# A change to a kernel

A Trainium2 kernel in raw Bass. Each change is traced through the code before it is run; then its result is given, and at the end why.

## The inputs

From the reference program:

~~~python
D_MODEL = 1024
BATCH = 1
SEQ = 1024
DEPTH = 1
GRID_W = 64
D_MIX = D_MODEL
GDN_WIDTH = D_MIX // 2
NA_WIDTH = D_MIX - GDN_WIDTH
GDN_HEAD_DIM = 128
GDN_HEADS = GDN_WIDTH // GDN_HEAD_DIM
NA_HEAD_DIM = 64
NA_HEADS = NA_WIDTH // NA_HEAD_DIM
CONV_WIDTH = 5
GDN_CHUNK = 64
GDN_CONV_CH = 3 * GDN_WIDTH
NA_WIN_R = 8
NA_WIN_C = 16
NA_QBLK_C = 16
NA_KSPAN_C = NA_QBLK_C + NA_WIN_C
D_FF = 4 * D_MODEL
DEEPNORM_ALPHA = (2 * DEPTH) ** 0.25
DEEPNORM_BETA = (8 * DEPTH) ** -0.25
LN_EPS = 1e-5
RMS_EPS = 1e-6
SPLIT_POINTS = (3 * GDN_WIDTH, 4 * GDN_WIDTH, 4 * GDN_WIDTH + 2 * GDN_HEADS, 4 * GDN_WIDTH + 4 * GDN_HEADS)
D_IN = 4 * GDN_WIDTH + 4 * GDN_HEADS + 3 * NA_WIDTH
_first_inputs = first_inputs
_narrow_inputs = first_inputs
HEAD_DIM = 64
N_HEADS = 8
N_KV_HEADS = 2
GQA_GROUP = N_HEADS // N_KV_HEADS
ATTN_WIDTH = N_HEADS * HEAD_DIM
KV_WIDTH = N_KV_HEADS * HEAD_DIM
CONV_WIDTH_2 = D_MODEL - ATTN_WIDTH
MIX_WIDTH = ATTN_WIDTH + CONV_WIDTH_2
WINDOW = 128
def setup_inputs(seed=0):
    out = dict(first_inputs(seed))
    for name, value in second_inputs(seed + 1).items():
        if name != "x":
            out[name + "_2"] = value
    for name, value in third_inputs(seed + 2).items():
        if name != "x":
            out[name + "_3"] = value
    return out
def setup_inputs(seed=0):
    import zlib
    import numpy as np
    out = dict(_drawn_inputs(seed))
    spreads = {}
    factors = {'meta_tokens_3': 5.038,
     'norm_mix_w_3': 3.19,
     'b_gate_3': 5.749,
     'gla_norm_w_3': 17.429,
     'norm_mlp_w_3': 8.0}
    for name, (base, spread) in spreads.items():
        noise = np.random.default_rng([zlib.crc32(name.encode()), seed]).standard_normal(out[name].shape)
        drawn = base * np.exp(spread * noise) if base else spread * noise
        out[name] = jnp.asarray(drawn.astype(out[name].dtype))
    for name, factor in factors.items():
        out[name] = (out[name] * factor).astype(out[name].dtype)
    return out
~~~

## The kernel

This version passes the check below. Parts that the changes do not touch are left out, as marked.

~~~python
from contextlib import ExitStack
import numpy as np
import concourse.bass as bass
from concourse import mybir
F32 = mybir.dt.float32
F32R = mybir.dt.float32r
I32 = mybir.dt.int32
ALU = mybir.AluOpType
ACT = mybir.ActivationFunctionType
AX = mybir.AxisListType
P = 128
D = 1024
DC = D // P
T = 1024
HALF = 512
# ... lines 16 to 29 left out
GRID = 64
# ... lines 31 to 39 left out
for _name, _w in [
# ... lines 41 to 44 left out
    ("mix_g_3", 8), ("b_gate", 2), ("gla_g", 1), ("conv_w_3", 12), ("mlp_g_3", 8), ("final_g", 8),
    ("eps5", 1), ("eps6", 1), ("zero", 1), ("one", 1),
]:
    PARAMS[_name] = (_n, _w)
    _n += _w
# ... lines 50 to 56 stand in the diff
GDN_LEVELS = 7
def lay_consts():
    i = np.arange(P)
    c = np.zeros((P, NCONST), np.float32)
    by_name = {
        "ident": np.eye(P), "ones": np.ones((P, P)),
        "ones_half": (i[:, None] // 64) == (i[None, :] // 64),
        "fold": (i[:, None] % 64) == np.arange(64)[None, :],
    }
    for name, (first, width) in CONSTS.items():
        c[:, first:first + width] = by_name[name]
# ... lines 68 to 78 left out
def lay_gdn_levels():
    s = np.arange(P)
    out = np.zeros((P, 2, P), np.float32)
    for d in range(2):
        for l in range(GDN_LEVELS):
            b, n = 1 << l, GRID >> l
            first = P - (P >> l)
            out[:, d, first:first + n] = (s[:, None] // (2 * b) == np.arange(n)[None, :]) & (s[:, None] // b % 2 == d)
# ... lines 87 to 92 left out
def build_program(nc, g):
    ctx = ExitStack()
    with ctx:
        base = -(-nc.sbuf_base // 64) * 64
        end = nc.sbuf_usable_end // 64 * 64
        class Region:
            def __init__(self, start, stop):
                self.at, self.stop = start, stop
            def take(self, name, shape, dt=F32):
                size = -(-4 * int(np.prod(shape[1:])) // 32) * 32
                assert self.at + size <= self.stop, (name, self.at + size - self.stop)
                t = nc.alloc_sbuf_tensor_at(name, shape, dt, offset=self.at)
                self.at += size
                return t
        def sem(name):
            return ctx.enter_context(nc.semaphore(name))
# ... lines 109 to 114 stand in the diff
        xT = keep.take("xT", [P, DC, T])
        w_raw, w_lo, w_hi = [], [], []
        for z in range(SLOTS):
            w_lo.append(Region(keep.at, end).take(f"w_lo{z}", [P, UNIT], F32R))
            w_raw.append(keep.take(f"w_raw{z}", [P, UNIT]))
# ... lines 120 to 125 stand in the diff
        ops_end = keep.at
        a_half = (ops_end - arena) // 2
# ... lines 128 to 133 stand in the diff
        h_lo = mlp.take("h_lo", [P, RING, HALF], F32R)
        u_act = mlp.take("u_act", [P, 2, HALF])
        u_sq = mlp.take("u_sq", [P, 2, HALF])
        out_at = mlp.at
        ps = ctx.enter_context(nc.psum_tensor("ps", [P, 8, HALF], F32))
# ... lines 139 to 149 left out
        loaded = sem("loaded")
# ... lines 151 to 157 left out
        class Unit:
            def __init__(self, kind, src=None, half=0, j=0, gr=0, pool="bg", meta=False, gate=None):
                self.kind, self.src, self.half, self.j, self.gr, self.pool = kind, src, half, j, gr, pool
# ... lines 161 to 164 left out
        NV = 4
# ... lines 166 to 201 left out
        def split_dve(dve, u):
            dve.wait_ge(w_hi_done[u.z], u.turn + 1)
            nc.vector.tensor_tensor(w_lo[u.z][:, :], w_raw[u.z][:, :], w_hi[u.z][:, :].bitcast(F32),
                                    ALU.subtract).then_inc(w_split[u.z], 1)
        def passes(z):
            return (w_hi[z], 0), (w_hi[z], 1), (w_lo[z], 0)
        def unit_pe(pe, u):
# ... lines 209 to 231 left out
            if u.kind == "down":
                for k in range(FG // P):
                    if u.j == 0:
                        pe.wait_ge(hid_ready, u.first + k + 1)
# ... lines 236 to 268 left out
        def unit_act(act, u):
# ... lines 270 to 279 left out
            if u.kind == "up":
                s = u.chunk % 2
                unit_done(act, u)
                bias = param("b1", 4 * u.gr + u.j) if u.bias else 0.0
                nc.scalar.activation(u_act[:, s, :], ps[:, u.bank, :], ACT.Relu, bias=bias).then_inc(bank_free(u), 1)
# ... lines 285 to 289 left out
        def unit_dve(dve, u):
# ... lines 291 to 299 left out
            if u in last_down:
                for c in range(2):
# ... lines 302 to 305 left out
                    one = tokens(u.half)[:, 2 * u.j + c, :]
                    nc.vector.tensor_tensor(one, one, ps[:, u.bank + c, :], ALU.add).then_inc(bank_free(u) if c else tail_added, 1)
# ... lines 308 to 310 left out
            if u.kind == "down":
                unit_done(dve, u)
                two = tokens(u.half)[:, 2 * u.j:2 * u.j + 2, :]
                nc.vector.tensor_tensor(two, two, ps[:, u.bank:u.bank + 2, :], ALU.add).then_inc(bank_free(u), 1)
            if u.kind == "out":
# ... lines 316 to 318 left out
                one = xT[:, u.j, u.half * HALF:(u.half + 1) * HALF]
                nc.vector.tensor_tensor(one, one, ps[:, u.bank, :], ALU.add).then_inc(bank_free(u), 1)
# ... lines 321 to 330 left out
        def mix_split_dve(dve, h, src, turn, chunks):
            for c in chunks:
                dve.wait_ge(mix_hi[h], DC * turn + c + 1)
                nc.vector.tensor_tensor(a[:, h, 1, c, META:W], src[:, c, :], a[:, h, 0, c, META:W].bitcast(F32),
                                        ALU.subtract).then_inc(mix_ready[h], 1)
        def mix_gate(turn):
            return lambda pe, h, k: pe.wait_ge(mix_ready[h], DC * turn + k + 1)
        n_names = ["pre", "sum", "cen", "sq", "rs", "scaled", "hi", "split"]
        n_sem = [{name: sem(f"n_{name}{h}") for name in n_names} for h in range(2)]
        n_count = [{name: 0 for name in n_names} for h in range(2)]
        class Norm:
            def __init__(self, half, gamma, beta=None, eps="eps6", split=True, res=None, after=None, chained=False, scratch=None, first=False):
                self.half, self.gamma, self.beta, self.eps, self.split, self.res = half, gamma, beta, eps, split, res
                self.after, self.chained, self.x = after, chained, tokens(half)
                self.q = mixh if scratch is None else scratch
                self.rs = self.q[:, DC - 1, :]
# ... lines 347 to 353 stand in the diff
            def wait(self, eng, name, n):
                eng.wait_ge(self.s[name], self.at[name] + n)
# ... lines 356 to 362 stand in the diff
            m.wait(act, "rs", 1)
            nc.scalar.activation(m.rs, m.rs, ACT.Exp, scale=-0.5).then_inc(m.s["rs"], 1)
        def square_act(m, i):
            nc.scalar.activation(m.q[:, 4 * i:4 * i + 4, :], m.x[:, 4 * i:4 * i + 4, :], ACT.Square).then_inc(m.s["sq"], 1)
        def hi_act(act, m, c, src, bias):
            m.wait(act, "scaled", c + 1)
            if bias is None:
                nc.scalar.activation(a[:, m.half, 0, c, META:W], src, ACT.Copy).then_inc(m.s["hi"], 1)
            else:
                nc.scalar.activation(a[:, m.half, 0, c, META:W], src, ACT.Identity, bias=bias).then_inc(m.s["hi"], 1)
        def fold_dve(m):
            nc.vector.tensor_tensor(m.q[:, 0:4, :], m.q[:, 0:4, :], m.q[:, 4:8, :], ALU.add).then_inc(m.s["pre"], 1)
        def fold_on_dve(dve, m, n):
# ... lines 376 to 393 stand in the diff
        def ln_act(act, m):
            yield
            yield
            m.wait(act, "cen", 1)
# ... lines 398 to 404 left out
            for part in range(2):
                for c in range(4 * part, 4 * part + 4):
                    if m.split:
                        hi_act(act, m, c, m.x[:, c, :], param(m.beta, c))
                    else:
                        m.wait(act, "scaled", c + 1)
                        nc.scalar.activation(m.x[:, c, :], m.x[:, c, :], ACT.Identity, bias=param(m.beta, c)).then_inc(m.s["hi"], 1)
                yield
            yield
        def ln_dve(dve, m):
            m.start(dve)
            nc.vector.tensor_tensor(m.q[:, 0:4, :], m.x[:, 0:4, :], m.x[:, 4:8, :], ALU.add).then_inc(m.s["pre"], 1)
            fold_on_dve(dve, m, 1)
            yield
            m.wait(dve, "sum", 1)
            for i in range(2):
                part = m.x[:, 4 * i:4 * i + 4, :]
                nc.vector.scalar_tensor_tensor(part, ps[:, m.bank, :].unsqueeze(1).to_broadcast([P, 4, HALF]), -1.0 / D, part,
                                               op0=ALU.mult, op1=ALU.add).then_inc(m.s["cen"], 1)
            yield
# ... lines 425 to 431 stand in the diff
                x = m.x[:, c, :]
                m.wait(dve, "hi", c + 1)
                nc.vector.scalar_tensor_tensor(a[:, m.half, 1, c, META:W], x, param(m.beta, c), a[:, m.half, 0, c, META:W].bitcast(F32),
                                               op0=ALU.add, op1=ALU.subtract).then_inc(m.s["split"], 1)
# ... lines 436 to 449 left out
                    low(c)
            yield
        RMS_PARTS = [(0, 3), (3, 6), (6, 8)]
        def rms_pe(pe, m):
# ... lines 454 to 460 stand in the diff
        def rms_act(act, m):
            m.start(act)
            square_act(m, 0)
            yield
# ... lines 465 to 473 left out
        def rms_dve(dve, m):
# ... lines 475 to 478 left out
            fold_on_dve(dve, m, 1)
            yield
            yield
            def low(c):
                m.wait(dve, "hi", c + 1)
                nc.vector.tensor_tensor(a[:, m.half, 1, c, META:W], m.q[:, c % 6, :], a[:, m.half, 0, c, META:W].bitcast(F32),
                                        ALU.subtract).then_inc(m.s["split"], 1)
# ... lines 486 to 503 left out
        def last_pe(pe, m):
            for _ in range(3):
                yield
            m.wait(pe, "pre", 3)
# ... lines 508 to 510 left out
                last = nc.tensor.matmul(ps[:, m.bank, :], const("ones"), m.q[:, c, :], start=(i == 0), stop=(i == 2))
            last.then_inc(m.s["sum"], 1)
            yield
        def last_act(act, m):
            for j in range(3):
# ... lines 516 to 519 left out
                for c in range(2 * j, min(2 * j + 2, POOL_TILES)):
                    nc.scalar.activation(m.x[:, c, :], m.x[:, c, :], ACT.Copy, scale=param(m.gamma, c)).then_inc(tail_gamma[0], 1)
# ... lines 522 to 528 left out
            m.wait(act, "sum", 1)
            nc.scalar.activation(u_act[:, 0, :], ps[:, m.bank, :], ACT.Ln, bias=param(m.eps), scale=1.0 / D).then_inc(m.s["rs"], 1)
            m.wait(act, "rs", 1)
            nc.scalar.activation(u_act[:, 1, :], u_act[:, 0, :], ACT.Exp, scale=-0.5).then_inc(m.s["rs"], 1)
            nc.scalar.activation(ps[:, m.bank + 1, :], u_act[:, 0, :], ACT.Exp, scale=-0.5).then_inc(m.s["rs"], 1)
            yield
        def last_fold_dve(dve, m):
            m.wait(dve, "pre", 2)
            nc.vector.tensor_tensor(m.q[:, 0, :], m.q[:, 0, :], m.q[:, 1, :], ALU.add).then_inc(m.s["pre"], 1)
        def last_dve(dve, m):
            yield
            for j in (1, 2):
                m.wait(dve, "sq", j + 1)
                if j == 2:
                    m.wait(dve, "pre", 1)
                nc.vector.tensor_tensor(m.q[:, 0:2, :], m.q[:, 0:2, :], m.q[:, 2 * j:2 * j + 2, :], ALU.add).then_inc(m.s["pre"], 1)
# ... lines 545 to 571 left out
        main = Region(mix_end, end)
# ... lines 573 to 579 left out
        staged_at = main.at
        staged = main.take("staged", [P, T])
        n_zq = [Region(staged_at + 2048 * i, end).take(f"n_zq{i}", [P, NP, P]) for i in range(2)]
        main_tail = Region(staged_at + 4096, end)
        o_part = Region(ops_end, mix_end)
# ... lines 585 to 587 left out
        g_sqh = Region(ops_end, mix_end).take("g_sqh", [P, T], F32R)
        g_sql = Region(ops_end + 4 * T, mix_end).take("g_sql", [P, T], F32R)
        first_rows = Region(ops_end + 8 * T, mix_end)
        g_row0 = [first_rows.take(f"g_row0{d}", [P, GH, P]) for d in range(2)]
        g_dec0 = [Region(ops_end + (4 + 2 * d) * T, mix_end).take(f"g_dec0{d}", [P, GH, P]) for d in range(2)]
        g_qk0 = [Region(ops_end + (12 + 2 * d) * T, mix_end).take(f"g_qk0{d}", [P, GH, P]) for d in range(2)]
        xs = Region(x_at, x_at + 4 * DC * T)
# ... lines 595 to 601 stand in the diff
        n_mask = xs2.take("n_mask", [P, GRID])
        G_LOG, G_CUM, G_TOT, G_BETA, G_NEGDEC, G_KDEC, G_LAST, G_TMP = range(8)
        G_CUMB, G_NCUM = G_TOT, G_TMP
        def gate(i):
            return g_gates[:, i].rearrange("p d c h -> p (d c h)")
        x_res = [sem(f"x_res{h}") for h in range(2)]
        g_names = ["tap", "silu", "sq", "sum", "ln", "rs", "norm", "tr", "vt"]
        g_split = sem("g_split")
        gp = {name: sem(f"gp_{name}") for name in g_names}
        g_pads, gg_in, gg_tr, gg, gg_act, gg_sum = (sem(name) for name in ["g_pads", "gg_in", "gg_tr", "gg", "gg_act", "gg_sum"])
        tail_gamma = (gg_tr, 2)
        stored, nb_in, nb_rows, nb_done = sem("stored"), sem("nb_in"), sem("nb_rows"), sem("nb_done")
        nv_pe, nv_act = sem("nv_pe"), sem("nv_act")
        def ab1_act(act, u):
            nc.scalar.activation(g_ab[:, :], ps[0:16, u.bank:u.bank + 2, :].rearrange("p b n -> p (b n)"), ACT.Copy)\
# ... lines 617 to 623 stand in the diff
                act.wait_ge(gp["tap"], NT * u.j)
            nc.scalar.activation(g_raw[:, 2:T + 2], banks(u.bank), ACT.Copy).then_inc(bank_free(u), 1)
        def store1_act(act, u):
            if u.nth:
                act.wait_ge(stored, 16 * u.nth)
# ... lines 629 to 638 left out
        def nv1_pe(pe, u):
# ... lines 640 to 645 left out
            end = u.j == NV - 1
            for at, b in enumerate(NV_LAST if end else range(TC)):
                t0 = META + P * (b % HB)
                for k in range(2):
                    for i, (w, low) in enumerate(passes(u.z)):
                        last = nc.tensor.matmul(ps[:, b, :], a[:, b // HB, low, 2 * u.j + k, t0:t0 + P], w[:, k * HALF:(k + 1) * HALF],
                                                start=(u.j == 0 and k == 0 and i == 0), stop=(end and k == 1 and i == 2))
                if end and at < TC - 1:
                    last.then_inc(nv_pe, 1)
                if end and at == 3:
                    pe.wait_ge(nv_act, NV_LAST.index(gbank(0, 2)) + 1)
                    keys_keys(pe, 0, 0)
                if end and at == 5:
# ... lines 659 to 661 left out
        def nv1_act(act):
            for at, b in enumerate(NV_LAST):
                if at < TC - 1:
                    act.wait_ge(nv_pe, at + 1)
# ... lines 666 to 677 left out
        def conv1_dve(dve, i):
# ... lines 679 to 684 left out
            for tap in range(NT):
# ... lines 686 to 688 left out
                else:
                    dve.wait_ge(gp["tap"], NT * i + tap)
                    ins = nc.vector.scalar_tensor_tensor(out[:, :], g_raw[:, tap:tap + T], w, out[:, :], op0=ALU.mult, op1=ALU.add)
                ins.then_inc(gp["tap"], 1)
        def heads_dve(dve):
            for step in range(3 * GH + 3):
                if step < 3 * GH:
                    conv1_dve(dve, step)
                h, t = (step - 3) // 3, (step - 3) % 3
                if step >= 3 and t < 2:
                    dve.wait_ge(gp["sq"], 2 * h + t + 1)
                    nc.vector.tensor_tensor(g_sql[:, :], g_sq[:, :], g_sqh[:, :].bitcast(F32), ALU.subtract).then_inc(g_split, 1)
                h, t = (step - 4) // 3, (step - 4) % 3
                if step >= 4 and t < 2:
# ... lines 703 to 707 left out
        def square1_act(act, h, j):
            n = 2 * h + j
            if n:
                act.wait_ge(gp["sum"], n)
# ... lines 712 to 714 left out
        def rstd1_act(act, h, j):
            n = 2 * h + j
            act.wait_ge(gp["sum"], n + 1)
            if h:
                act.wait_ge(gp["norm"], n - 1)
            nc.scalar.activation(g_rs[j][:, :], banks(4), ACT.Ln, bias=param("eps6")).then_inc(gp["ln"], 1)
            act.wait_ge(gp["ln"], n + 1)
            nc.scalar.activation(g_rs[j][:, :], g_rs[j][:, :], ACT.Exp, scale=-0.5).then_inc(gp["rs"], 1)
        def heads_act(act):
            for step in range(3 * GH + 3):
                h, t = (step - 3) // 3, (step - 3) % 3
# ... lines 726 to 733 stand in the diff
                        nc.scalar.activation(g_act[h % 2][j][:, :], g_act[h % 2][j][:, :], ACT.Silu).then_inc(gp["silu"], 1)
                    act.preload_act_table_set(LOG_EXP)
                    square1_act(act, h, 0)
                if t == 1:
# ... lines 738 to 744 left out
        def heads_pe(pe):
            for step in range(3 * GH + 3):
                h, t = (step - 3) // 3, (step - 3) % 3
                if step >= 3 and t:
# ... lines 749 to 752 left out
                    for b in range(2):
                        for i, part in enumerate((g_sqh, g_sql)):
                            last = nc.tensor.matmul(ps[:, 4 + b, :], ones_r[:, :], part[:, b * HALF:(b + 1) * HALF], start=(i == 0), stop=(i == 1))
                    last.then_inc(gp["sum"], 1)
                if step >= 3 and t == 1:
# ... lines 758 to 763 left out
                    for c in range(TC):
                        last = nc.tensor.transpose(banks(6)[:, c * P:(c + 1) * P], g_act[h % 2][2][:, c * P:(c + 1) * P], const("ident"))
# ... lines 766 to 770 left out
        def gates_pe(pe):
# ... lines 772 to 774 left out
                last = nc.tensor.transpose(ps[:, 6, c * 16:(c + 1) * 16], g_ab[:, c * P:(c + 1) * P], const("ident")[0:16, 0:16])
# ... lines 776 to 780 left out
            nc.tensor.matmul(ps[:, 6, 0:64], const("ones"), gate(G_LOG), start=True, stop=True).then_inc(gg_sum, 1)
            yield
            pe.wait_ge(gg, 11)
            nc.tensor.transpose(ps[0:2 * TC * GH, 7, P:2 * P], gate(G_CUM), const("ident")).then_inc(gg_tr, 1)
            yield
        def gates_dve(dve):
            steps = [0]
            def step(ins):
# ... lines 789 to 794 left out
            bias = param("dt_bias", 0, 8).rearrange("p (d h) -> p d h", d=2)
# ... lines 796 to 817 left out
            step(nc.vector.tensor_tensor(gate(G_CUMB), gate(G_CUM), gate(G_TMP), ALU.subtract))
            step(nc.vector.tensor_scalar(gate(G_NCUM), gate(G_CUM), -1.0, None, ALU.mult))
            step(nc.vector.scalar_tensor_tensor(gate(G_NEGDEC), gate(G_NEGDEC), -1.0, gate(G_BETA), op0=ALU.mult, op1=ALU.mult))
# ... lines 821 to 823 left out
            nc.vector.memset(g_raw[:, T + 2:T + 4], 0.0).then_inc(g_pads, 1)
            yield
        def gates_act(act):
# ... lines 827 to 831 left out
            nc.scalar.activation(gate(G_TMP), gate(G_TMP), ACT.Ln, bias=param("one")).then_inc(gg_act, 1)
# ... lines 833 to 844 left out
        def front_pe(pe):
            a_half, b_half = ln_in
            def add(bank, tile, start, stop):
                return nc.tensor.matmul(ps[:, bank, :], const("ones"), tile, start=start, stop=stop)
            def squares(m, bank):
                for i in range(DC // 2):
                    m.wait(pe, "sq", i + 1)
                    for c in (2 * i, 2 * i + 1):
# ... lines 853 to 858 stand in the diff
                last = add(4, a_half.x[:, c, :], c == 0, c == DC - 1)
            last.then_inc(a_half.s["sum"], 1)
            pe.wait_ge(x_in[1][0], 16)
            for c in range(2):
                add(6, b_half.x[:, c, :], c == 0, False)
            squares(a_half, 5)
            for i in range(3):
                b_half.wait(pe, "pre", i + 1)
                last = add(6, b_half.q[:, i, :], False, i == 2)
            last.then_inc(b_half.s["sum"], 1)
# ... lines 869 to 881 left out
                        if h and k == DC - 1:
                            last.then_inc(mm_done[u.z], 1)
        def residual_act(act, m, c):
            m.wait(act, "split", c + 1)
# ... lines 886 to 891 stand in the diff
                    two = slice(2 * i, 2 * i + 2)
                    nc.scalar.activation(m.q[:, two, :], m.x[:, two, :], ACT.Square).then_inc(m.s["sq"], 1)
            def high(m, c):
                hi_act(act, m, c, m.x[:, c, :], param("ln_in_b", c))
            squares(a_half)
            for u in early1:
                split_act(act, u)
            rstd_act(act, a_half, 5, 2)
            squares(b_half)
            for c in range(2):
                high(a_half, c)
# ... lines 903 to 913 left out
        def front_dve(dve):
            a_half, b_half = ln_in
            def centre(m, bank):
                m.wait(dve, "sum", 1)
# ... lines 918 to 921 left out
            def low(m, c):
                m.wait(dve, "hi", c + 1)
                nc.vector.scalar_tensor_tensor(a[:, m.half, 1, c, META:W], m.x[:, c, :], param(m.beta, c), a[:, m.half, 0, c, META:W].bitcast(F32),
                                               op0=ALU.add, op1=ALU.subtract).then_inc(m.s["split"], 1)
            centre(a_half, 4)
            for i in range(3):
                dve.wait_ge(x_in[1][i + 1], 16)
                nc.vector.tensor_tensor(b_half.q[:, i, :], b_half.x[:, 2 * i + 2, :], b_half.x[:, 2 * i + 3, :], ALU.add).then_inc(b_half.s["pre"], 1)
# ... lines 930 to 974 left out
        go = {name: sem(f"go_{name}") for name in ["sq", "sum", "ln", "rs", "norm", "end"]}
# ... lines 976 to 1009 left out
        def quads(d):
            first = GRID * d + 32 * d
# ... lines 1012 to 1015 left out
        def lev_mask(l, d):
            n = GRID >> l
            first = P - (P >> l)
# ... lines 1019 to 1033 left out
        def identity_act(act, d):
            nc.scalar.activation(g_Dt[d][:, :, :], const("ident").unsqueeze(1).to_broadcast([P, GH, P]), ACT.Copy).then_inc(gs["ident"], 1)
        def first_level(dve, n, d):
# ... lines 1037 to 1043 left out
            dve.wait_ge(gs["ident"], once(n, d))
            dve.wait_ge(gs["lev"], level(n, d, 0))
            part = halves(g_Dt[d][:, :, :], 0, 1 - d)
            nc.vector.tensor_tensor(part, part, halves(g_gu[d][:, :, :], 0, 1 - d), ALU.subtract).then_inc(gs["Dt"], 1)
# ... lines 1048 to 1089 left out
                    last = nc.tensor.transpose(pbank(b)[:, h, :], src[:, h, :], const("ident"))
# ... lines 1091 to 1198 left out
        def gdn_dve(dve):
# ... lines 1200 to 1202 left out
            for n, s in gdn_slots():
# ... lines 1204 to 1229 left out
                if 1 <= s <= 12 and s % 2 == 0 and n >= 0:
                    if l == NL - 1:
                        dve.wait_ge(gs["X"], upper(n, 1, l))
                    for d in range(2):
                        dve.wait_ge(gs["X"], upper(n, d, l))
                        for part, pairs in quarters(l) if l < NL - 1 else [(side(d), slice(0, 1))]:
                            block = halves(g_Dt[d][:, :, :], l, 1 - d)[part, :, pairs]
                            ins = nc.vector.tensor_tensor(block, block, halves(pbank(gbank(d, 2)), l, 1 - d)[part, :, pairs], ALU.subtract)
                        ins.then_inc(gs["Dt"], 1)
                if s in (2, 4) and 0 < n < TC:
# ... lines 1240 to 1242 left out
                    for h in range(GH):
                        ins = nc.vector.scalar_tensor_tensor(g_S[d][:, h, :], g_S[d][:, h, :], gcol(G_LAST, m, d, h),
                                                             pbank(gbank(d, 0))[:, h, :], op0=ALU.mult, op1=ALU.add)
                    ins.then_inc(gs["S"], 1)
                if s in (7, 9) and n > 0:
# ... lines 1248 to 1250 left out
                    for h in range(GH):
                        ins = nc.vector.scalar_tensor_tensor(g_R[d][:, h, :], pbank(gbank(d, 0))[:, h, :], gcol(G_NEGDEC, n, d, h),
# ... lines 1253 to 1263 left out
        def gdn_pool(pool):
            pool.wait_ge(gg_in, 32)
            pool.wait_ge(gp["norm"], 2 * GH)
            for d in range(2):
                pool.wait_ge(row_in[d], 16)
                nc.gpsimd.tensor_tensor(g_dec0[d][:, :, :], gmask(d, 2), rows_of(0, d), ALU.subtract).then_inc(gs["t1"], 1)
            for d in range(2):
                nc.gpsimd.tensor_tensor(g_qk0[d][:, :, :], rows_of(0, d), gmask(d, 1), ALU.add).then_inc(gs["t0"], 1)
            for n in range(TC):
# ... lines 1273 to 1279 left out
                if n + 1 < TC:
                    for d in range(2):
                        pool.wait_ge(row_in[d], 16 * (n + 2))
                        pool.wait_ge(gs["A"], once(n, d))
                        nc.gpsimd.tensor_tensor(g_dec[d][:, :, :], gmask(d, 2), rows_of(n + 1, d), ALU.subtract).then_inc(gs["t1"], 1)
# ... lines 1285 to 1328 left out
                    last = nc.tensor.transpose(ps[:, 6 + c % 2, t * P:(t + 1) * P], n_s[:, c, t * P:(t + 1) * P], const("ident"))
# ... lines 1330 to 1371 left out
                                last = nc.tensor.matmul(ps[part, 7, c * GRID:(c + 1) * GRID], n_z[part, c, :], const("fold")[part, :],
                                                        start=True, stop=True)
                        last.then_inc(na["f"], 1)
                yield
        def na_act(act):
# ... lines 1377 to 1386 left out
            for i in range(GDN_STEPS):
                for k, p in na_rows(i):
# ... lines 1389 to 1405 left out
                    if p == 10:
# ... lines 1407 to 1410 left out
                        nc.scalar.activation(n_small[:, N_R, :], n_small[:, N_R, :], ACT.Exp, scale=-0.5).then_inc(na["r"], 1)
# ... lines 1412 to 1424 left out
        def na_dve(dve):
            def biased(k, c):
# ... lines 1427 to 1429 left out
                for j, (t0, t1, _, dr) in enumerate(spans(k)):
                    bias = n_bias[:, c, dr:dr + (t1 - t0) // GRID, :].rearrange("p r x -> p (r x)")
# ... lines 1432 to 1466 left out
        OUT_FIRST = 14 * (TC // 2 + 1)
        def out_at_slot(n, s):
            pieces = []
            for i in range(IN_LOOP):
                at = 14 * n + s - OUT_FIRST - 7 * i
# ... lines 1472 to 1483 left out
        def out_sum(pe, i, bank):
            pe.wait_ge(go["sq"], i + 1)
            nc.tensor.matmul(ps[:, bank, :], const("ones"), four(squares(i)), start=True, stop=True).then_inc(go["sum"], 1)
        def out_rs(act, i, bank):
            act.wait_ge(go["sum"], i + 1)
            nc.scalar.activation(four(squares(i)), ps[:, bank, :], ACT.Ln, bias=param("eps6"), scale=1.0 / P).then_inc(go["ln"], 1)
            act.wait_ge(go["ln"], i + 1)
            nc.scalar.activation(squares(i), squares(i), ACT.Exp, scale=-0.5).then_inc(go["rs"], 1)
        def out_norm(dve, i):
# ... lines 1493 to 1497 left out
            nc.vector.tensor_tensor(part, part, g_qT[:, :, toks(OUT_CHUNKS[i])], ALU.mult).then_inc(go["end"], 1)
# ... lines 1499 to 1532 left out
        def mix1_lo(dve, h, places):
            for i in places:
                c = MIX_ORDER[i]
                dve.wait_ge(mix_hi[h], i + 1)
                nc.vector.tensor_tensor(a[:, h, 1, c, META:W], mixT[:, c, h * HALF:(h + 1) * HALF], a[:, h, 0, c, META:W].bitcast(F32),
                                        ALU.subtract).then_inc(mix_ready[h], 1)
# ... lines 1539 to 1546 left out
        def end1_act(act):
# ... lines 1548 to 1553 left out
            act.wait_ge(go["end"], 6)
# ... lines 1555 to 1561 left out
        def late1_act(act):
# ... lines 1563 to 1569 left out
            act.wait_ge(go["end"], 8)
# ... lines 1571 to 1684 left out
        (sq_sq, sq_raw, sq_sum, sq_ln, sq_rs, sq_done) = (sem(f"sq_{name}") for name in ["sq", "raw", "sum", "ln", "rs", "done"])
# ... lines 1686 to 1693 left out
        def t5_pool(pool):
            pool.wait_ge(go["end"], TC)
# ... lines 1696 to 1725 left out
        def hist2_act(act, h):
            if h:
                act.wait_ge(sa["end"], sa0["end"] + HB)
# ... lines 1729 to 1766 left out
        def v2_act(act, u):
            nc.scalar.activation(s_vT[u.half][:, :], ps[:, u.bank, :], ACT.Copy).then_inc(bank_free(u), 1)
# ... lines 1769 to 1771 left out
                last = nc.tensor.transpose(ps[:, u.bank, c * P:(c + 1) * P], s_vT[u.half][:, c * P:(c + 1) * P], const("ident"))
# ... lines 1773 to 1783 left out
                nc.tensor.matmul(ps[:, qks2[h][i].bank + 1, :], const("ones_half"), mixh[:, i % 2, :], start=True, stop=True)\
                    .then_inc(sq_sum, 1)
                yield
        def norm2_act(act, h):
            for i in range(NQK):
# ... lines 1789 to 1793 left out
                nc.scalar.activation(rs, ps[:, qks2[h][i].bank + 1, :], ACT.Ln, bias=param("eps6"), scale=1.0 / HD).then_inc(sq_ln, 1)
                act.wait_ge(sq_ln, n + 1)
                nc.scalar.activation(rs, rs, ACT.Exp, scale=-0.5).then_inc(sq_rs, 1)
# ... lines 1797 to 1820 left out
        def swa_pe(pe, h):
            w = s_w[h]
            def turn(b, c):
                pe.wait_ge(sa["p"], sa0["p"] + HQ * b + 2 * c + 2)
                first = 1 if b == 0 else 0
# ... lines 1826 to 1830 left out
            def weigh(b, n, c):
                pe.wait_ge(sa["ptc"], sa0["ptc"] + 4 * b + c + 1)
                first = 1 if b == 0 else 0
# ... lines 1834 to 1846 left out
            for n in range(HB):
# ... lines 1848 to 1873 left out
                if n:
                    pe.wait_ge(sa["end"], sa0["end"] + b)
# ... lines 1876 to 1885 left out
        def swa_act(act, h):
# ... lines 1887 to 1899 left out
            for n in range(HB):
# ... lines 1901 to 1916 left out
                nc.scalar.activation(s_small[:, S_R, 0:1], s_small[:, S_LN, 0:1], ACT.Exp, scale=-0.5).then_inc(sa["r"], 1)
# ... lines 1918 to 1920 left out
        def swa_dve(dve, h):
            w = s_w[h]
            sinks = param("sinks", 0, HQ)
            def outputs(b, n):
                dve.wait_ge(sa["o"], sa0["o"] + b + 1)
                nc.vector.tensor_tensor(mixh[:, 0:4, n * P:(n + 1) * P], ps[:, 7, :].rearrange("p (c x) -> p c x", c=4),
                                        param("attn_g", 0, 4).unsqueeze(2).to_broadcast([P, 4, P]), ALU.mult).then_inc(sa["end"], 1)
            for n in range(HB):
                b = HB * h + n
                ks = keys_of(b)
                for c in range(4):
                    dve.wait_ge(sa["s"], sa0["s"] + 4 * b + c + 1)
                    out, bias = (t[:, 4 * (c // 2):4 * (c // 2) + 4, ks].rearrange("p (j v) x -> p j v x", v=2)[:, :, c % 2, :]
                                 for t in (w["s"], s_bias))
                    scores = ps[:, 4 + c // 2 + 2 * (c % 2), :].rearrange("p (j x) -> p j x", j=2)[:, :, ks]
                    nc.vector.scalar_tensor_tensor(out, scores, float(HD) ** -0.5, bias, op0=ALU.mult, op1=ALU.add).then_inc(sa["sc"], 1)
# ... lines 1937 to 1941 left out
                nc.vector.tensor_tensor(s_small[:, S_SINK, :], sinks, s_small[:, S_MAX, :], ALU.subtract).then_inc(sa["neg"], 1)
# ... lines 1943 to 1969 left out
        def cnorm_pe(pe, h):
            def add(bank):
                nc.tensor.matmul(ps[:, bank, :], const("ones"), c_w[h][:, 0, :], start=True, stop=True).then_inc(cn["sum"], 1)
            yield
            pe.wait_ge(sa["sc"], sa0["sc"] + 4 * HB * (h + 1))
            pe.wait_ge(cn["pre"], cn0["pre"] + 6 * h + 2)
# ... lines 1976 to 1978 left out
            pe.wait_ge(cn["pre"], cn0["pre"] + 6 * h + 4)
# ... lines 1980 to 1983 left out
            pe.wait_ge(cn["pre"], cn0["pre"] + 6 * h + 6)
# ... lines 1985 to 1987 left out
        def cnorm_act(act, h):
            y = mixh[:, CC:, :]
            def rstd(i):
                act.wait_ge(cn["sum"], cn0["sum"] + 3 * h + 2 + i)
                nc.scalar.activation(c_rs[h][:, :], ps[:, 6 - i, :], ACT.Ln, bias=param("eps6"), scale=1.0 / CW).then_inc(cn["ln"], 1)
                act.wait_ge(cn["ln"], cn0["ln"] + 2 * h + i + 1)
                nc.scalar.activation(c_rs[h][:, :], c_rs[h][:, :], ACT.Exp, scale=-0.5).then_inc(cn["rstd"], 1)
# ... lines 1995 to 2001 left out
            for j in range(CC):
                act.wait_ge(cn["norm"], cn0["norm"] + CC * h + j + 1)
                nc.scalar.activation(y[:, j, :], y[:, j, :], ACT.Silu, bias=param("cln_b", j)).then_inc(cn["silu"], 1)
# ... lines 2005 to 2010 left out
            act.wait_ge(sa["end"], sa0["end"] + HB * (h + 1))
# ... lines 2012 to 2015 left out
            for j in range(CC):
                act.wait_ge(cn["end"], cn0["end"] + CC * h + j + 1)
                mix_split_act(act, h, mixh, [CC + j])
            yield
        def cnorm_dve(dve, h):
            y = mixh[:, CC:, :]
            def fold(n):
                nc.vector.tensor_tensor(c_w[h][:, 0:2, :], c_w[h][:, 0:2, :], c_w[h][:, 2:4, :], ALU.add).then_inc(cn["pre"], 1)
                fold_two(n)
            def fold_two(n):
                dve.wait_ge(cn["pre"], cn0["pre"] + 6 * h + 2 * n + 1)
                nc.vector.tensor_tensor(c_w[h][:, 0, :], c_w[h][:, 0, :], c_w[h][:, 1, :], ALU.add).then_inc(cn["pre"], 1)
            dve.wait_ge(c_tap, CC * CK * (h + 1))
            nc.vector.tensor_tensor(c_w[h][:, 0:2, :], y[:, 0:2, :], y[:, 2:4, :], ALU.add).then_inc(cn["pre"], 1)
            fold_two(0)
            yield
            dve.wait_ge(cn["sum"], cn0["sum"] + 3 * h + 1)
# ... lines 2033 to 2048 left out
            for j in range(CC):
                nc.vector.scalar_tensor_tensor(y[:, j, :], y[:, j, :], param("cout_g", j), c_rs[h][:, :], op0=ALU.mult, op1=ALU.mult)\
                    .then_inc(cn["end"], 1)
# ... lines 2052 to 2056 left out
        LP, LK, LV = 2, 64, P
# ... lines 2058 to 2077 left out
        first = Region(vt_at, lop.stop)
# ... lines 2079 to 2108 left out
        def gla_pool(pool):
            pool.wait_ge(sa["end"], sa0["end"] + 2 * HB)
# ... lines 2111 to 2119 left out
                last = nc.tensor.matmul(ps[:, 6, 0:META], const("ones"), m_sq[:, c, :], start=(c == 0), stop=(c == DC - 1))
# ... lines 2121 to 2123 left out
        def meta_act(act):
# ... lines 2125 to 2128 left out
            nc.scalar.activation(m_rs[:, :], ps[:, 6, 0:META], ACT.Ln, bias=param("eps6"), scale=1.0 / D).then_inc(meta, 1)
            act.wait_ge(meta, 3)
            nc.scalar.activation(m_rs[:, :], m_rs[:, :], ACT.Exp, scale=-0.5).then_inc(meta, 1)
# ... lines 2132 to 2136 left out
        def meta_dve(dve):
# ... lines 2138 to 2146 left out
            nc.vector.tensor_tensor(a[:, 0, 1, :, 0:META], m_y[:, :, :], a[:, 0, 0, :, 0:META].bitcast(F32), ALU.subtract).then_inc(meta, 1)
# ... lines 2148 to 2164 left out
        def wg3_act(act, u):
            nc.scalar.activation(view3(u, l_t[:, u.j, :]), unit_out(u), ACT.Identity, bias=param("b_gate", u.j)).then_inc(bank_free(u), 1)
# ... lines 2167 to 2191 left out
        def b3_dve(dve, u):
            unit_done(dve, u)
            y = mixh[:, CC + u.j, :]
            dve.wait_ge(k_tap, SK * (CC * u.half + u.j) + SK)
# ... lines 2196 to 2208 left out
                last = nc.tensor.transpose(ps[:, u.bank, c * P:(c + 1) * P], l_vf[:, u.j % 2, c * P:(c + 1) * P], const("ident"))
            if u.meta:
                last = nc.tensor.transpose(ps[0:META, u.bank + 1, 0:P], l_v16[:, u.j, :], const("ident"))
            return last
        def vt3_act(act, u):
            if u.j == 0:
                for e in bs3[u.half]:
                    own_free(act, e)
                act.wait_ge(l_scan, 2 * u.half + 2)
# ... lines 2218 to 2221 left out
        def k3_act(act, u):
            if u.j == 0:
                act.wait_ge(l_scan, 2 * u.half + 2)
# ... lines 2225 to 2236 left out
        def gate3_act(act, h):
# ... lines 2238 to 2243 left out
            nc.scalar.activation(l_a[:, :, s], l_a[:, :, s], ACT.Ln, bias=param("one")).then_inc(l_gate, 1)
            yield
            yield
        def gate3_dve(dve, h):
# ... lines 2248 to 2254 left out
            nc.vector.scalar_tensor_tensor(l_t[:, :, s], l_t[:, :, s], 0.0, l_a[:, :, s], op0=ALU.min, op1=ALU.subtract).then_inc(l_gate, 1)
# ... lines 2256 to 2260 left out
                    ins = nc.vector.tensor_tensor_scan(l_b[:, j, t0:t1], const("ones")[:, 0:t1 - t0], l_t[:, j, t0:t1], 0.0,
                                                       ALU.mult, ALU.add)
# ... lines 2263 to 2281 left out
        def state_act(act):
# ... lines 2283 to 2285 left out
            nc.scalar.activation(ke[:, :, 0:META], ke[:, :, 0:META], ACT.Exp, scale=GATE).then_inc(l_meta, 1)
# ... lines 2287 to 2398 left out
        def gla_dve(dve, h):
            w = l_w[h]
            scale = float(LK) ** -0.5
            def finish(n, c):
# ... lines 2403 to 2406 left out
                for j in range(LP):
                    for i in range(2):
                        rows = slice(LK * i, LK * i + LK)
                        ins = nc.vector.scalar_tensor_tensor(l_S[rows, j, :], l_S[rows, j, :], l_small[rows, L_LAST, j:j + 1],
                                                             ps[rows, 6 + j, i * LV:(i + 1) * LV], op0=ALU.mult, op1=ALU.add)
                ins.then_inc(gl["end"], 1)
            def away(n, b, l):
# ... lines 2414 to 2419 left out
                for j in range(LP):
                    view = b[:, j, :].rearrange("p (n x) -> p n x", x=2 * m)
                    r = view[:, :, m - 1:m].to_broadcast([P, P // (2 * m), 2 * m])
                    ins = nc.vector.tensor_tensor(e[:, j, :].rearrange("p (n x) -> p n x", x=2 * m), view, r, ALU.subtract)
# ... lines 2424 to 2481 left out
                last = nc.tensor.matmul(ps[:, 4 + i, :], const("ones"), l_w[h]["sq"][:, i, :], start=True, stop=True)
# ... lines 2483 to 2527 left out
        def mlp_half(name, h, bias=False):
# ... lines 2529 to 2625 left out
        def norm_segment(key, m, bank=4):
# ... lines 2627 to 2731 left out
        one = [(u, ()) for u in proj1]
# ... lines 2733 to 2881 left out
def kernel(**inputs):
# ... lines 2883 to 2901 left out
    def first(w):
# ... lines 2903 to 2911 left out
    def paired(v):
        v = np.asarray(v)
        first = v[:512].reshape((2, 4, 64) + v.shape[1:]).swapaxes(0, 1).reshape(v[:512].shape)
        return np.concatenate([first, v[512:]], 0)
    def third(w):
        q, kk, v, gg, r, b, c, x = np.split(np.asarray(w), np.cumsum([256, 256, 512, 512, 16, 512, 512]), 1)
        one = lambda t, j: t[:, j * P:(j + 1) * P]
        parts = [np.pad(r, ((0, 0), (0, P - 16)))]
# ... lines 2920 to 2966 left out
~~~

## The check

Each version is built for the chip and then run in the instruction-level simulator with its race detector on. The run must end, and the outputs must be finite and agree with the reference within bounds. A version can fail by a data race, a semaphore race, a deadlock, NaN or inf, wrong values, a read of memory that it has not written, or a refusal by the build. The simulator fills memory that was never written with NaN and refuses most reads of bytes that still belong to an earlier tile. The race detector takes semaphore waits and drains, with what follows from them, as order. Queue order serves between TensorE's matmuls and transposes, except in the row-tile case below; on another engine it does not order a compute instruction's write after an earlier compute instruction's read, whatever the distance. It also counts as data races, when nothing orders them, two engines on one PSUM bank and 32-partition quadrant, reads included; two matmuls from different row tiles of one tiling mode into one bank and quadrant; and two Pool instructions in which different Q7 cores both read or both write the same 16 partitions, the cores being counted from each operand's start partition. A wait on an engine's compute instruction covers its earlier compute instructions. Most reads of SBUF or PSUM bytes last written under another tensor's name are refused, padding included.

## Change 1, to the kernel above

~~~diff
--- before.py
+++ after.py
@@ -50,7 +50,7 @@
 NPARAM = _n
 CONSTS = {}
 _n = 0
-for _name, _w in [("ident", 128), ("ones", 128), ("ones_half", 128), ("fold", 64)]:
+for _name, _w in [("ident", 128), ("ones_half", 128), ("fold", 64)]:
     CONSTS[_name] = (_n, _w)
     _n += _w
 NCONST = _n
@@ -109,6 +109,8 @@
         def param(name, j=0, n=1):
             return params[:, bass.ds(j + PARAMS[name][0], n)]
         def const(name):
+            if name == "ones":
+                return ones_r[:, :].bitcast(F32)
             return consts[:, CONSTS[name][0]:CONSTS[name][0] + CONSTS[name][1]]
         keep = Region(base, end)
         x_at = keep.at
@@ -120,6 +122,7 @@
             w_hi.append(keep.take(f"w_hi{z}", [P, UNIT], F32R))
         params = keep.take("params", [P, NPARAM])
         consts = keep.take("consts", [P, NCONST])
+        ones_r = keep.take("ones_r", [P, P], F32R)
         resb = keep.take("resb", [P, 2, DC])
         arena = keep.at
         a = keep.take("a", [P, 2, 2, DC, W], F32R)
@@ -128,6 +131,7 @@
         mix_end = ops_end + DC * T * 4
         mixT = Region(ops_end, mix_end).take("mixT", [P, DC, T])
         mlp = Region(ops_end, end)
+        mixh_r = Region(mlp.at, end).take("mixh_r", [P, DC, HALF], F32R)
         mixh = mlp.take("mixh", [P, DC, HALF])
         norm_b = Region(mlp.at, end).take("norm_b", [P, DC, HALF])
         h_hi = mlp.take("h_hi", [P, RING, HALF], F32R)
@@ -347,7 +351,7 @@
                 self.s, c = n_sem[half], n_count[half]
                 self.at = dict(c)
                 shift = beta is not None
-                pre, parts = (3 * half, DC // 2) if first else (6 if shift else 3, 2)
+                pre, parts = (3 * half, DC // 2) if first else (10 if shift else 5, 2)
                 for name, n in [("pre", pre), ("sum", 2 if shift else 1), ("cen", parts if shift else 0), ("sq", parts),
                                 ("rs", 2), ("scaled", DC), ("hi", DC if split or shift else 0), ("split", DC if split else 0)]:
                     c[name] += n
@@ -356,7 +360,8 @@
             def gate(self):
                 return lambda pe, h, k: pe.wait_ge(self.s["split"], self.at["split"] + k + 1)
         def sums(pe, m, bank):
-            nc.tensor.matmul(ps[:, bank, :], const("ones"), m.q[:, 0, :], start=True, stop=True).then_inc(m.s["sum"], 1)
+            nc.tensor.matmul(ps[:, bank, :], ones_r[:, :], mixh_r[:, 2, :], start=True, stop=False)
+            nc.tensor.matmul(ps[:, bank, :], ones_r[:, :], mixh_r[:, 3, :], start=False, stop=True).then_inc(m.s["sum"], 1)
         def rstd_act(act, m, bank, nth):
             m.wait(act, "sum", nth)
             nc.scalar.activation(m.rs, ps[:, bank, :], ACT.Ln, bias=param(m.eps), scale=1.0 / D).then_inc(m.s["rs"], 1)
@@ -376,18 +381,22 @@
             m.wait(dve, "pre", n)
             nc.vector.tensor_tensor(m.q[:, 0:2, :], m.q[:, 0:2, :], m.q[:, 2:4, :], ALU.add).then_inc(m.s["pre"], 1)
             m.wait(dve, "pre", n + 1)
-            nc.vector.tensor_tensor(m.q[:, 0, :], m.q[:, 0, :], m.q[:, 1, :], ALU.add).then_inc(m.s["pre"], 1)
+            nc.vector.tensor_tensor(mixh_r[:, 2, :], m.q[:, 0, :], m.q[:, 1, :], ALU.add).then_inc(m.s["pre"], 1)
+            m.wait(dve, "pre", n + 2)
+            nc.vector.tensor_tensor(m.q[:, 0, :], m.q[:, 0, :], mixh_r[:, 2, :].bitcast(F32), ALU.subtract).then_inc(m.s["pre"], 1)
+            m.wait(dve, "pre", n + 3)
+            nc.vector.tensor_tensor(mixh_r[:, 3, :], m.q[:, 0, :], m.q[:, 1, :], ALU.add).then_inc(m.s["pre"], 1)
         def scale_dve(m, c, out):
             nc.vector.scalar_tensor_tensor(out, m.x[:, c, :], param(m.gamma, c), m.rs, op0=ALU.mult, op1=ALU.mult)\
                 .then_inc(m.s["scaled"], 1)
         LN_STEPS, RMS_STEPS = 8, 7
         def ln_pe(pe, m):
             yield
-            m.wait(pe, "pre", 3)
+            m.wait(pe, "pre", 5)
             sums(pe, m, m.bank)
             for _ in range(3):
                 yield
-            m.wait(pe, "pre", 6)
+            m.wait(pe, "pre", 10)
             sums(pe, m, m.bank + 1)
             for _ in range(4):
                 yield
@@ -425,7 +434,7 @@
             yield
             m.wait(dve, "sq", 2)
             fold_dve(m)
-            fold_on_dve(dve, m, 4)
+            fold_on_dve(dve, m, 6)
             yield
             yield
             def low(c):
@@ -454,7 +463,7 @@
             yield
             yield
             yield
-            m.wait(pe, "pre", 3)
+            m.wait(pe, "pre", 5)
             sums(pe, m, m.bank)
             for _ in range(4):
                 yield
@@ -595,7 +604,6 @@
         g_raw = xs.take("g_raw", [P, T + 4])
         g_act = [[xs.take(f"g_act{i}{j}", [P, T]) for j in range(3)] for i in range(2)]
         g_bytok = xs.take("g_bytok", [2 * TC * GH, P])
-        ones_r = xs.take("ones_r", [P, P], F32R)
         xs2 = Region(x_at, x_at + 4 * DC * T)
         n_k = xs2.take("n_k", [P, NP, T])
         n_bias = xs2.take("n_bias", [P, NP, 2 * KR - 1, GRID])
@@ -617,7 +625,7 @@
                 .then_inc(bank_free(u), 1)
         def cv1_act(act, u):
             if u.j == 0:
-                act.wait_ge(g_pads, 1)
+                act.wait_ge(g_pads, 2)
                 for h in range(2):
                     act.wait_ge(x_landed[h], 32)
             else:
@@ -726,8 +734,6 @@
                 if step < 3:
                     yield
                     continue
-                if step == 3:
-                    nc.scalar.activation(ones_r[:, :], const("ones"), ACT.Copy)
                 if t == 0:
                     for j in range(3):
                         act.wait_ge(gp["tap"], NT * (3 * h + j + 1))
@@ -853,6 +859,7 @@
                         last = add(bank, m.q[:, c, :], c == 0, c == DC - 1)
                 last.then_inc(m.s["sum"], 1)
             pe.wait_ge(loaded, 32)
+            pe.wait_ge(g_pads, 1)
             for c in range(DC):
                 if c % 2 == 0:
                     pe.wait_ge(x_in[0][c // 2], 16)
@@ -886,6 +893,8 @@
             nc.scalar.activation(m.x[:, c, :], m.x[:, c, :], ACT.Identity, bias=resb[:, 0, c:c + 1], scale=ALPHA).then_inc(x_res[m.half], 1)
         def front_act(act):
             a_half, b_half = ln_in
+            act.wait_ge(loaded, 32)
+            nc.scalar.activation(ones_r[:, :], const("ident"), ACT.Identity, bias=param("one"), scale=0.0).then_inc(g_pads, 1)
             def squares(m):
                 for i in range(DC // 2):
                     m.wait(act, "cen", i + 1)
~~~

### Trace

1. The hunks, in the diff's order.
   - `CONSTS` loses `"ones"`, 128 columns.
   - `const("ones")` returns `ones_r[:, :].bitcast(F32)`.
   - `ones_r` is taken in `keep` after `consts`.
   - `mixh_r`, F32R, is placed at the address of `mixh`.
   - Norm `pre` totals go from 6/3 to 10/5.
   - `sums` becomes two F32R matmuls on chunks 2 and 3.
   - `fold_on_dve` grows from two instructions to four.
   - `ln_pe` waits for 5 and 10, the second LN fold starts at 6, and `rms_pe` waits for 5.
   - The old `ones_r` in `xs` goes.
   - `cv1_act` waits for `g_pads` 2.
   - The old ACT copy into `ones_r` goes.
   - `front_pe` waits for `g_pads` 1.
   - `front_act` waits for `loaded` 32, writes `ones_r` and increments `g_pads`.

2. Space. `consts` shrinks by 128*4 = 512 bytes per partition and `ones_r` adds 512, both multiples of 32. So `resb`, `arena`, `a` and `ops_end` keep their addresses. `mixh_r` is taken through a temporary `Region(mlp.at, end)`, so `mlp.at` does not advance and `mixh` begins on the same byte. `xs` only loses a tensor. The host's `lay_consts` iterates `CONSTS`, so its unused `"ones"` entry does no harm.

3. Who writes `ones_r` before its first read? `nc.scalar.activation(ones_r[:, :], const("ident"), ACT.Identity, bias=param("one"), scale=0.0)` follows `act.wait_ge(loaded, 32)`. That is the count that `front_pe` already used before its ones matmuls. The input is the identity, which is finite, so each element is 0*x + 1 = 1.0, as ScalarE computes func(scale*in + bias). The value 1.0 survives F32R rounding. Is `params` within those 32? The first `rstd_act` on ACT uses `param(m.eps)`, and the printed chain behind it (`cen`, then `sum`, then PE's `loaded` wait) has only the same 32. The loading lines are left out, but this dependence is the one the unchanged code has.

4. First reader: PE in `front_pe`, after `pe.wait_ge(g_pads, 1)`. Later PE uses follow that wait. DVE reads `const("ones")` in the scan near the end, long after `centre` waited for `sum`, which PE increments after its `g_pads` wait. That carries ACT's write to DVE. The removed activation in `heads_act` had no increment and took no wait with it, and `heads_pe` now reads bytes written much earlier.

5. Can the wait `g_pads >= 1` be met by DVE's memset instead? The DVE memset in `gates_dve` comes after `front_dve`, whose `centre(a_half, 4)` waits for `sum`. That `sum` comes from a matmul issued after PE passed `g_pads >= 1`. So the DVE increment is always second and the wait has one meaning. `cv1_act` needs ACT's 1 plus DVE's 1 = 2, so it still covers the pads. With 1 it would have been met too early; 2 is the full count. PE waits for ACT, ACT waits only for `loaded`, and any ACT work before `front_act` is unaffected. Could that wait stop ACT from issuing the loads? Already `squares` in `front_act` depended on `cen` and through PE on `loaded`, so such loads could not stand later than that, and no load is printed between. No cycle appears.

6. `fold_on_dve`, LN, base 0. The first add gives `pre` = 1. Wait 1: q[0:2] += q[2:4], `pre` = 2. Wait 2: hi = q0+q1 into `mixh_r[2]`, `pre` = 3. Wait 3: q0 = q0 - hi, `pre` = 4. Wait 4: `mixh_r[3]` = q0 + q1, `pre` = 5. PE waits 5. Second pass: `fold_dve` gives 6; `fold_on_dve(dve, m, 6)` waits 6, 7, 8, 9 and ends at 10, which PE waits for. The total of 10 matches `c["pre"]`. RMS: 1 + 4 = 5, matching its wait and total. The `first` norms keep 3*half, as their three `pre` increments are in `front_dve`. The last norm counts its own 3 from `at`, which earlier corrected totals set.

7. Write after read inside the fold. Chunk 2 is overwritten after the wait for the instruction that read q[2:4]. Chunk 3 likewise. Writing q0 follows the wait for the instruction that read q0. The same-engine reads of fresh results each have a semaphore wait, which the Trainium skill's VectorE page requires.

8. Names. `mixh_r[2]` is written under that name before the subtract reads it bitcast, and both chunks are so written before PE reads them. Is a stale `mixh` read of chunks 2 or 3 possible afterwards? In LN, `square_act` writes q 0:4 and 4:8 under `mixh` before `fold_dve` reads them. In RMS, `low(c)` reads q[c % 6], and the source is the scaled output, written by `scale_dve` after `rs`. Part of that body is left out, but `scaled` is counted before `hi` in the printed `hi_act`. `rs` sits in chunk 7, apart from the two.

9. Does anything overwrite chunks 2 and 3 while PE reads them? In LN, squares follow `cen`, which follows `sum`, incremented by the second matmul. In RMS, scaling follows `rs`, which follows `sum`. A wait on the second matmul covers the first.

10. A norm given a `scratch` other than `mixh` would have `m.q` different from `mixh`, while `sums` and the fold use `mixh_r`. The arithmetic stays right as the fold reads `m.q` and writes `mixh_r`; only a concurrent user of `mixh` would suffer. The printed functions for `norm_b`-like use (front: `add(6, b_half.q[...])`) and for the last norm (`last_dve`, `last_pe`) call neither `sums` nor `fold_on_dve`. The constructor calls are left out, so no conflict can be shown.

11. Numbers and legality. hi is the rounded sum; (q0 - hi) + q1 is the remainder, rounded again to F32R, so hi + lo carries nearly fp32 precision. Both operands of each matmul are F32R, 512 columns in one bank, with `start=True, stop=False` then `start=False, stop=True`: the second adds to the first. The other matmuls use the F32 bitcast of ones beside F32 data, so the types match. DVE tensor writes to F32R SBUF are already used for `w_lo`.

12. Weighing: the riskiest new accesses are the two names on `mixh` chunks 2 and 3, closed by the waits 5 and 10 and by the rewrite under `mixh` before any later read. The doubled use of `g_pads` is closed by `centre`'s `sum` wait. No printed line leads to a fault; left-out norm constructors are the remaining doubt. The forecast is a pass.

Verdict before the run: it passes the check (chance of passing: 83 in 100).

### Result

The version passed the check. It also gave the right result on a Trainium2 chip.

## Why change 1 passed

A near version read memory that it had not written, or went out of bounds:

~~~text
RuntimeError: Attempt to read data for sbuf tensor consts_64 (id: 21) accessed memory that's potentially conflicting with
  - ones_r_63 (line 104, 
~~~

From that version to this one:

~~~diff
--- before.py
+++ after.py
@@ -51,5 +51,5 @@
 CONSTS = {}
 _n = 0
-for _name, _w in [("ident", 128), ("ones", 128), ("ones_half", 128), ("fold", 64)]:
+for _name, _w in [("ident", 128), ("ones_half", 128), ("fold", 64)]:
     CONSTS[_name] = (_n, _w)
     _n += _w
@@ -110,4 +110,6 @@
             return params[:, bass.ds(j + PARAMS[name][0], n)]
         def const(name):
+            if name == "ones":
+                return ones_r[:, :].bitcast(F32)
             return consts[:, CONSTS[name][0]:CONSTS[name][0] + CONSTS[name][1]]
         keep = Region(base, end)
@@ -120,6 +122,6 @@
             w_hi.append(keep.take(f"w_hi{z}", [P, UNIT], F32R))
         params = keep.take("params", [P, NPARAM])
-        ones_r = Region(keep.at + 4 * CONSTS["ones"][0], end).take("ones_r", [P, P], F32R)
         consts = keep.take("consts", [P, NCONST])
+        ones_r = keep.take("ones_r", [P, P], F32R)
         resb = keep.take("resb", [P, 2, DC])
         arena = keep.at
@@ -892,4 +894,6 @@
         def front_act(act):
             a_half, b_half = ln_in
+            act.wait_ge(loaded, 32)
+            nc.scalar.activation(ones_r[:, :], const("ident"), ACT.Identity, bias=param("one"), scale=0.0).then_inc(g_pads, 1)
             def squares(m):
                 for i in range(DC // 2):
@@ -899,6 +903,4 @@
             def high(m, c):
                 hi_act(act, m, c, m.x[:, c, :], param("ln_in_b", c))
-            act.wait_ge(loaded, 32)
-            nc.scalar.activation(ones_r[:, :], const("ones"), ACT.Copy).then_inc(g_pads, 1)
             squares(a_half)
             for u in early1:
~~~

The easiest place to break is the bytes behind `ones`. They are now read in two ways, as an F32R operand in `sums` and as F32 through `const("ones")`. The near version took `ones_r` with `Region(keep.at + 4 * CONSTS["ones"][0], end)`, on top of the ones columns of `consts`, and wrote it with an ACT copy. `const("ones")` there still returned a slice of `consts`. Its message names a read of `consts_64` that conflicts with `ones_r_63`. The check's own rule decides: most reads of bytes last written under another tensor's name are refused, this one among them. The message does not name the reading instruction; likely it is a ones matmul of `front_pe`.

Here `"ones"` is gone from `CONSTS`, `ones_r` has its own 512 bytes after `consts`, and `return ones_r[:, :].bitcast(F32)` sends each `const("ones")` to the tensor that was written. With no loaded ones left to copy, the value comes from `scale=0.0` and `bias=param("one")` over the finite identity. That write follows `act.wait_ge(loaded, 32)`, and PE waits for `g_pads` 1 before its first use.

The other shared bytes, `mixh_r` over `mixh`, hold because chunks 2 and 3 are written as `mixh_r` before `sums` reads them and rewritten under `mixh` before any later read under that name.

The trace in hindsight. The forecast was right. Steps 2 to 4 decided it: `ones_r` has its own 512 bytes, a writer after `loaded` 32, and PE's wait for `g_pads` 1. They cover the bytes of the near version's fault, though step 12 ranks the `mixh` chunks as riskier. The counts hold: 1 + 4 = 5 for RMS, 5 + 5 = 10 for LN.

One sentence of step 11 is too broad: the matmuls of `heads_pe` take `ones_r[:, :]` itself beside the F32R `g_sqh` and `g_sql`, not the F32 bitcast. The types match there too, so the verdict does not change. 

Step 5 rests on left-out lines for where `gates_dve` runs, steps 8 and 10 for the RMS body and the norm constructors. Step 6 leaves one thing out: a last norm built with the default arguments books 5 on `pre` while its printed code increments 3 times, which is harmless only if no later norm on that half uses the count. The result settles these doubts for the simulator, and the chip's right result agrees.

To carry over. When a constant gets a second view in another dtype, check that every reader uses the name under which those bytes were last written, and that the write waits for its inputs and is waited for by the first reader.
